# A change to a kernel

A Trainium2 kernel in Tile. Each change is traced through the code before it is run; then its result is given, and at the end why.

## The inputs

From the reference program:

~~~python
D_MODEL = 2048
BATCH = 1
SEQ = 512
DEPTH = 1
DEC_BATCH = 8
DEC_SEQ = 8
PAST_LEN = 1024
PAGE_SIZE = 128
N_RET_HEADS = 8
RET_DK = 128
RET_DV = 128
RET_CHUNK = 128
ROPE_BASE = 10000.0
N_DIFF_HEADS = 8
DIFF_D = 64
DIFF_DV = 2 * DIFF_D
Q_BLOCK = 128
N_BUCKETS = 32
MAX_EXACT = N_BUCKETS // 2
MAX_DISTANCE = 128
N_MEM = 256
N_XHEADS = 4
X_HEAD_DIM = 128
D_FF = -(-8 * D_MODEL // (3 * 256)) * 256
RMS_EPS = 1e-6
RET_W = N_RET_HEADS * RET_DV
DIFF_W = N_DIFF_HEADS * DIFF_DV
MIX_WIDTH = RET_W + DIFF_W
IN_COLS = (N_RET_HEADS * RET_DK, N_RET_HEADS * RET_DK, RET_W, RET_W,
           N_DIFF_HEADS * 2 * DIFF_D, N_DIFF_HEADS * 2 * DIFF_D, DIFF_W)
D_IN = sum(IN_COLS)
IN_SPLITS = tuple(int(v) for v in np.cumsum(IN_COLS)[:-1])
kernel_name = 'hymba_retention_diffattn_decoder_step'
~~~

The reference program's inputs, by name, type and shape:

~~~text
x_prompt: float32 [1, 512, 2048]
x_sample: float32 [8, 8, 2048]
cache_k: float32 [1, 80, 128, 8, 128]
cache_v: float32 [1, 80, 128, 8, 128]
state_ret: float32 [1, 8, 8, 128, 128]
cache_mem_k: float32 [1, 8, 256, 4, 128]
cache_mem_v: float32 [1, 8, 256, 4, 128]
page_table: int32 [8, 8]
mem_prompt: float32 [1, 256, 2048]
rel_bias: float32 [32, 8]
norm_pre_mix: float32 [1, 2048]
norm_post_mix: float32 [1, 2048]
norm_pre_x: float32 [1, 2048]
norm_post_x: float32 [1, 2048]
norm_pre_ffn: float32 [1, 2048]
norm_post_ffn: float32 [1, 2048]
norm_mem: float32 [1, 2048]
w_in: float32 [1, 2048, 7168]
w_out: float32 [1, 2048, 2048]
ret_gn: float32 [1, 1024]
diff_gn: float32 [1, 1024]
lam_q1: float32 [1, 64]
lam_k1: float32 [1, 64]
lam_q2: float32 [1, 64]
lam_k2: float32 [1, 64]
w_xq: float32 [1, 2048, 512]
w_xk: float32 [1, 2048, 512]
w_xv: float32 [1, 2048, 512]
w_xo: float32 [1, 512, 2048]
w_gate: float32 [1, 2048, 5632]
w_up: float32 [1, 2048, 5632]
w_down: float32 [1, 5632, 2048]
~~~

## The kernel

This version passes the check below. Parts that the changes do not touch are left out, as marked.

~~~python
import math
from contextlib import ExitStack
from types import SimpleNamespace
import numpy as np
import concourse.bacc as bacc
import concourse.bass as bass
import concourse.tile as tile
from concourse import mybir
from concourse._compat import with_exitstack
from concourse.bass_utils import run_bass_kernel_spmd
from concourse.masks import make_identity
F32 = mybir.dt.float32
# ... lines 13 to 20 left out
P = 128
D = 2048
KT = D // P
TP, NB, TS = 512, 8, 8
NS = NB * TS
T = TP + NS
HN = T // 2
# ... lines 28 to 30 left out
NMEM = 256
# ... lines 32 to 39 left out
GPM, GQM, GPX, GQX, GPF, GQF, GMEM, GRET, GDIF = 0, 16, 32, 48, 64, 80, 96, 112, 120
@with_exitstack
def step_kernel(ctx: ExitStack, tc: tile.TileContext, a: dict, o: dict):
    nc = tc.nc
    V, S, G, TE, SY = nc.vector, nc.scalar, nc.gpsimd, nc.tensor, nc.sync
    def act(out, in_, func, **kw):
        S.activation(out, in_, func, **kw)
    cp = ctx.enter_context(tc.tile_pool(name="cp", bufs=1))
    wp = ctx.enter_context(tc.tile_pool(name="wp", bufs=2))
    tg = ctx.enter_context(tc.tile_pool(name="tg", bufs=5))
    ap_ = ctx.enter_context(tc.tile_pool(name="acts", bufs=1))
    dp = ctx.enter_context(tc.tile_pool(name="dp", bufs=1, space=DRAM))
    ident = cp.tile([P, P], F32, name="ident")
    make_identity(nc, ident)
    ones = cp.tile([P, P], F32, name="ones")
    G.memset(ones, 1.0)
    epst = cp.tile([P, 1], F32, name="epst")
# ... lines 57 to 62 stand in the diff
    x2d = dp.tile([KT, P, T], F32, name="x2d")
    fd = dp.tile([FT - 8 * NFC, P, T], F32, name="fd")
    fo = dp.tile([NFC, 4, 7, P, T], F32, name="fo")
    def bank(name):
        return pa.tile([P, 512], F32, tag="a", name=name)
    def t576(name):
        return tg.tile([P, T], F32, tag="t576", name=name)
# ... lines 70 to 75 left out
    def wsplit(raw, name, n=1024):
        hi = wp.tile([P, 1024], F32R, tag="whi", name=f"wh_{name}")[:, :n]
        act(hi, raw, AF.Copy)
# ... lines 79 to 82 left out
    def wload(src, name, n=1024):
        return wsplit(wraw(src, name, n), name, n)
    def split(hi, lo, src, gain=None):
        if gain is None:
            act(hi, src, AF.Copy)
            V.tensor_tensor(lo, src, hi.bitcast(F32), ALU.subtract)
        else:
            act(hi, src, AF.Copy, scale=gain)
            V.scalar_tensor_tensor(lo, src, gain, hi.bitcast(F32), ALU.mult, ALU.subtract)
    def xhalves(hi, lo):
        return (hi[:, :HN], lo[:, :HN]), (hi[:, HN:], lo[:, HN:])
    def mm3(outs, w, x, start, stop):
        whi, wlo = w
        for i, (ws, xi) in enumerate(((whi, 0), (whi, 1), (wlo, 0))):
            for po, h in outs:
                TE.matmul(po, ws, x[h][xi], start=start and i == 0, stop=stop and i == 2)
    def dpair(name):
        t = pd.tile([P, 2, 512], F32, tag="d", name=name)
        outs = [(t[:, 0, :HN], 0), (t[:, 1, :HN], 1)]
        return outs, [(t[:, :, :HN], halves)]
    def apair(name, bk=None):
        t0, t1 = (bk or bank)(name + "a"), (bk or bank)(name + "b")
        outs = [(t0[:, :HN], 0), (t1[:, :HN], 1)]
        return outs, [(t0[:, :HN], lambda t: t[:, :HN]), (t1[:, :HN], lambda t: t[:, HN:T])]
    def gemm_block(src, xs, evac, name, order=None):
# ... lines 108 to 110 left out
        ws = None
        for i in range(nk):
            if i % 8 == 0:
                ws = wload(src[order[i] // 8], f"{name}_{i}")
            k = order[i]
            mm3(outs, (ws[0][:, k % 8, :], ws[1][:, k % 8, :]), xs[k], i == 0, i == nk - 1)
        evac(parts)
    def gemm_group(src, xs, evacs, name, order, prep, prs=None, pre=None, raw=None):
# ... lines 119 to 121 left out
        for c in range(KT // 2):
            ws = wload(src[c], f"{name}_{c}", nb * 2 * P)
# ... lines 124 to 126 left out
            for i in (2 * c, 2 * c + 1):
                k = order[i]
                for j in range(nb):
                    wi = 2 * j + i - 2 * c
                    mm3(prs[j][0], (ws[0][:, wi, :], ws[1][:, wi, :]), xs[k], i == 0, i == KT - 1)
# ... lines 132 to 138 left out
    def raw_evac(dst, parts, eng=0):
        for i, (ps, vw) in enumerate(parts):
            if i % 2 < eng:
                V.tensor_copy(vw(dst), ps)
            else:
                act(vw(dst), ps, AF.Copy)
    def bcast_rstd(accs, out, n, width, tag, bk=None, dve=True):
        accs = accs if isinstance(accs, list) else [accs]
        bk = bk or bank
        cw = next(c for c in (128, 96, 64) if width % c == 0)
        nch = width // cw
        pr = bk(f"{tag}_pr")
        for i in range(nch):
            for j, acc in enumerate(accs):
                TE.matmul(
                    pr[:cw, i : i + 1],
                    acc[:, i * cw : (i + 1) * cw],
                    ones[:, 0:1],
                    start=j == 0,
                    stop=j == len(accs) - 1,
                )
        r = cp.tile([P, 8], F32, tag="rsm", name=f"{tag}_r", bufs=2)
        act(r[:cw, :nch], pr[:cw, :nch], AF.Sqrt, scale=1.0 / n, bias=epst[:cw])
        V.reciprocal(r[:cw, :nch], r[:cw, :nch])
        if dve:
            V.tensor_tensor(
                out[:cw].rearrange("p (c j) -> p c j", j=cw),
                ident[:cw, :cw].unsqueeze(1).to_broadcast([cw, nch, cw]),
                r[:cw, :nch].unsqueeze(2).to_broadcast([cw, nch, cw]),
                ALU.mult,
            )
        else:
            for i in range(nch):
                act(out[:cw, i * cw : (i + 1) * cw], ident[:cw, :cw], AF.Copy, scale=r[:cw, i : i + 1])
        nh = (width + 511) // 512
        w = width // nh
        pbs = [bk(f"{tag}_ps{i}") for i in range(nh)]
        for i in range(nh):
            TE.matmul(pbs[i][:, :w], ones[:cw], out[:cw, i * w : (i + 1) * w], start=True, stop=True)
        for i in range(nh):
            o_ = out[:, i * w : (i + 1) * w]
            if i == nh - 1 and dve:
                V.tensor_copy(o_, pbs[i][:, :w])
            else:
                act(o_, pbs[i][:, :w], AF.Copy)
    SL = [f"ac{i}" for i in range(32)] + [f"sx{i}" for i in range(24)]
    spool = {}
    def slot(i, name, dtype=F32):
        pool = ap_ if i < 32 else spool["s2"]
        return pool.tile([P, T], dtype, tag=SL[i], name=name)
# ... lines 189 to 194 left out
    def opslot(op, st):
        return op * 8 + st
    O11, O2H, O2L, OAH, OAL, OBH, OBL = range(7)
# ... lines 198 to 201 left out
    def strassen_env(fp, fbank):
# ... lines 203 to 206 left out
        def w2(name):
            return fp.tile([P, 1024], F32, tag="wraw2", name=name, bufs=3)
# ... lines 209 to 215 left out
        def put_x(k, y, gain, b12=None):
# ... lines 217 to 226 left out
                p1 = hl(b12 or fp.tile([P, T], F32R, tag="b12", name=f"b12_{st}", bufs=2))
# ... lines 228 to 231 left out
        def build_t(st):
            b11, b12 = xgs[st][:, :HN], xgs[st][:, HN:]
            b21, b22 = xgs[st + 8][:, :HN], xgs[st + 8][:, HN:]
            ta = fp.tile([P, T], F32, tag="tt", name=f"ta{st}", bufs=2)
            tb = fp.tile([P, T], F32, tag="tt", name=f"tb{st}", bufs=2)
# ... lines 237 to 253 left out
        def strassen(b0, b1, nm, tfirst=False):
# ... lines 255 to 260 left out
            def prod(bk, w, op, first):
                for st in range(8):
                    for i, (wx, xi) in enumerate(((0, 0), (0, 1), (1, 0))):
                        TE.matmul(
# ... lines 265 to 269 left out
                            skip_group_check=True,
                        )
            def ctmp(name):
                return fp.tile([P, HN], F32, tag="ctmp", name=f"{name}{nm}", bufs=4)
# ... lines 274 to 289 left out
            def p2():
                prod(X, wsplit3(a12, f"p2{nm}"), O21, False)
                act(t0[:, :HN], X[:, :HN], AF.Copy)
# ... lines 293 to 306 left out
        return SimpleNamespace(ops=ops, hx=hx, w2=w2, put_x=put_x, build_t=build_t, strassen=strassen)
    with ExitStack() as pha:
# ... lines 309 to 314 left out
        kvd = dp.tile([NS, 8, 2 * P], F32, name="kvd")
        ph1 = pha.enter_context(ExitStack())
        spool["s2"] = ph1.enter_context(tc.tile_pool(name="s2a", bufs=1))
        fa = ph1.enter_context(tc.tile_pool(name="fa", bufs=1))
# ... lines 319 to 321 left out
        e1 = strassen_env(fa, fb1)
        acc = fa.tile([P, T], F32, name="acc0")
        def prep_x(k):
            xk = t576(f"x{k}")
            SY.dma_start(xk, a["xT"][k])
            e1.put_x(k, xk, gains[:, GPM + k : GPM + k + 1])
            if k == 0:
                act(acc, xk, AF.Square)
            else:
                act(xk, xk, AF.Square)
                V.tensor_tensor(acc, acc, xk, ALU.add)
        inr = [t576(f"inr{j}") for j in range(4)]
        gemm_group(
            a["w_in_g"],
            e1.hx,
# ... lines 337 to 343 left out
        for i in range(3):
            S.dma_start(rawd[i], inr[i])
        for st in range(8):
            e1.build_t(st)
# ... lines 348 to 352 left out
        TE.matmul(lps[:, :2], ones[:64], lamp, start=True, stop=True)
# ... lines 354 to 360 left out
        V.tensor_scalar(dgn, gains[:, GDIF : GDIF + 8], 1.0 - LAM_INIT, None, ALU.mult)
        pti = e1.w2("pti")[:, :64].bitcast(I32)
        SY.dma_start(pti, a["page_table"].to_broadcast([P, NB * NPG]))
        ptf = e1.w2("ptf")[:, :64]
# ... lines 365 to 368 left out
        V.tensor_copy(iof, io)
        idx = cA.tile([P, NB * NPG], U32, name="idx")
        V.tensor_scalar(idx, ptf, float(P), iof, ALU.mult, ALU.add)
        rb33 = cA.tile([33, 8], F32, name="rb33")
        SY.dma_start(rb33[:32], a["rel_bias"])
        G.memset(rb33[32:33, :], NEG)
        ohp = e1.w2("ohp")[:33, :BW]
# ... lines 376 to 381 stand in the diff
            TE.matmul(p0[:8], rb33, ohp[:, :512], start=True, stop=True)
            TE.matmul(p1[:8, : BW - 512], rb33, ohp[:, 512:], start=True, stop=True)
            act(row[:, :512], p0[:8], AF.Copy)
            act(row[:, 512:], p1[:8, : BW - 512], AF.Copy)
            SY.dma_start(br8d, row)
            for h in range(8):
                SY.dma_start(biasd[h], br8d[h : h + 1, :].to_broadcast([P, BW]))
        newm = cA.tile([P, 8], F32, name="newm")
        SY.dma_start(newm, a["newm"])
        selp = e1.w2("selp")[:, :128]
# ... lines 392 to 396 left out
        def gate_out(h, t):
            V.tensor_tensor(t, t, rstd, ALU.mult)
            act(t, t, AF.Silu)
            S.dma_start(gd[h], t)
        def fin_in(b, t):
            h = b % 8
            if b >= 48 or 40 <= b < 48:
                V.tensor_tensor(t, t, rstd, ALU.mult)
                S.dma_start(o["vT" if b >= 48 else "kT"][h], t)
            elif b >= 32:
                V.scalar_tensor_tensor(t, t, 0.125, rstd, ALU.mult, ALU.mult)
                S.dma_start(qd[h], t)
            elif b >= 24:
                gate_out(h, t)
            else:
                S.dma_start(rawd[RAW[b]], t)
        units = [(32 + h, 40 + h) for h in range(8)] + [(48 + 2 * i, 49 + 2 * i) for i in range(4)]
        units += [(25, 26), (27, 28), (4, 5), (6, 7)]
        for n, (b0, b1) in enumerate(units):
            steps = e1.strassen(a["w_in"][b0], a["w_in"][b1], f"in{n}")
            next(steps)
            if n == 0:
                bcast_rstd(acc, rstd, D, T, "rs0", fb1, dve=False)
                gate_out(0, inr[3])
# ... lines 421 to 426 stand in the diff
        pda = pha.enter_context(tc.tile_pool(name="pda", bufs=3, space=PSUM))
        paa = pha.enter_context(tc.tile_pool(name="paa", bufs=3, space=PSUM))
        pua = pha.enter_context(tc.tile_pool(name="pua", bufs=1, space=PSUM))
        pra = pha.enter_context(tc.tile_pool(name="pra", bufs=1, space=PSUM))
        def bank_a(name):
            return paa.tile([P, 512], F32, tag="a", name=name)
        def rbank(name):
            return pra.tile([P, 512], F32, tag="r", name=name)
        def half_block(src, xs, evac, name, order=NAT):
            ps = [None, None]
            NSP = 2
            for c in range(2):
# ... lines 439 to 442 left out
                for q in range(NSP):
                    n = 8 // NSP
                    sl = slice(q * n * P, (q + 1) * n * P)
                    split(hi[:, sl], lo[:, sl], raw[:, sl])
# ... lines 447 to 454 left out
        tA = pha.enter_context(tc.tile_pool(name="tA", bufs=2))
# ... lines 456 to 463 left out
        def kvt(name, w=1024):
            return tA.tile([P, 1024], F32, tag="kv", name=name, bufs=5)[:, :w]
        for st in range(8):
            t = t576(f"xh{st}")
            SY.dma_start(t[:, :HN], a["xT"][st][:, HN:])
            p1 = hl(slot(opslot(OAH, st), f"xh{st}", F32R))
            split(p1[0], p1[1], t[:, :HN], gains[:, GPM + st : GPM + st + 1])
            acts[st] = (e1.ops[O11][st], p1)
            acts[st + 8] = e1.hx[st + 8]
        qts = tA.tile([P, 8, NS], F32, name="qts", bufs=1)
        kts = tA.tile([P, 8, NS], F32, name="kts", bufs=1)
        vts = tA.tile([NS, 8, P], F32, name="vts", bufs=1)
        msb = tA.tile([P, 8, NS], F32, name="msb", bufs=1)
# ... lines 477 to 482 left out
        def prep_samples():
# ... lines 484 to 486 left out
            for g in range(2):
                pvs = sbank(f"vns{g}")
                for hh in range(4):
                    h = 4 * g + hh
                    SY.dma_start(msb[:, h, :], o["vT"][h][:, TP:])
                    TE.transpose(pvs[:NS, hh * P : (hh + 1) * P], msb[:, h, :], ident)
                V.tensor_copy(vts[:, 4 * g : 4 * g + 4, :].rearrange("p h v -> p (h v)"), pvs[:NS])
# ... lines 494 to 498 left out
        def prep_sample_bias():
# ... lines 500 to 507 left out
            for i in range(2):
# ... lines 509 to 511 left out
                V.tensor_tensor(
                    lt,
                    rb4.unsqueeze(2).to_broadcast([P, 8, 16]),
                    msel[:, i : i + 1, :].to_broadcast([P, 8, 16]),
# ... lines 516 to 534 left out
        def to_cols(on, nm, bk=None):
# ... lines 536 to 545 left out
        def diff_prompt(h):
# ... lines 547 to 562 left out
            pv = bank_a(f"vn{h}")
            for i in range(4):
                TE.transpose(pv[:, i * P : (i + 1) * P], v[:, i * P : (i + 1) * P], ident)
            vn = t512(f"vn{h}")
# ... lines 567 to 616 left out
        def sample_unit(b):
# ... lines 618 to 629 left out
            for c in range(2):
                ps = sbank(f"s{nm}_{c}")
                for c2 in range(4):
                    kc = kv_load(a["ck"], b * NPG + 4 * c + c2, f"k{nm}_{c}_{c2}")
                    for e in range(2):
                        for hp in range(4):
                            h = 2 * hp + e
                            TE.matmul(
# ... lines 638 to 642 left out
                                skip_group_check=True,
# ... lines 644 to 657 left out
            for e in range(2):
                for hp in range(4):
                    h = 2 * hp + e
                    TE.matmul(
# ... lines 662 to 666 left out
                        skip_group_check=True,
# ... lines 668 to 693 left out
            def ov(i, w, vals):
                for hp in range(4):
                    c0 = i * 64 + hp * 16
                    TE.matmul(
# ... lines 698 to 702 left out
                        skip_group_check=True,
# ... lines 704 to 769 left out
        def ret_head(h, q, k, v):
# ... lines 771 to 774 left out
            pk, pv = rbank(f"rkn{h}"), rbank(f"rvn{h}")
# ... lines 776 to 778 left out
            kn, vn = r512(f"rkn{h}"), r512(f"rvn{h}")
# ... lines 780 to 785 left out
            kvs = tA.tile([NS, 2 * P], F32, tag="kvs", name=f"kvs{h}", bufs=1)
# ... lines 787 to 848 left out
            for g in range(2):
                pg = pos[:, g * P : (g + 1) * P]
                s0 = tA.tile([P, 4, P], F32, tag="s0", name=f"s0_{h}_{g}", bufs=1)
                SY.dma_start(s0, a["state"][h][:, 4 * g : 4 * g + 4, :])
                TE.matmul(
# ... lines 854 to 858 left out
                    skip_group_check=True,
                )
                for j in range(4):
                    c0 = TP + 8 * (4 * g + j) - 24
                    TE.matmul(
# ... lines 864 to 868 left out
                        skip_group_check=True,
# ... lines 870 to 886 left out
            act(
# ... lines 888 to 890 left out
                scale=gcol,
            )
            return om
        def ret_gate(h, om):
# ... lines 895 to 906 left out
            S.dma_start(mixd[h], gt)
        prep_ret()
        for h in range(8):
# ... lines 910 to 918 left out
            elif h < 7:
                S.dma_start(omd[h - NGA], om)
        for h in range(NGA, 8):
            ret_gate(h, om)
    spool["s2"] = ctx.enter_context(tc.tile_pool(name="s2", bufs=1))
    y1 = ctx.enter_context(ExitStack())
    y1p = y1.enter_context(tc.tile_pool(name="y1", bufs=1))
    acc1 = y1p.tile([P, T], F32, name="acc1")
    rsb = y1p.tile([P, T], F32, name="rsb")
    ph2 = ExitStack()
    fb = ph2.enter_context(tc.tile_pool(name="fb", bufs=1))
    pf2 = ph2.enter_context(tc.tile_pool(name="pf2", bufs=8, space=PSUM))
    def fb2(name):
        return pf2.tile([P, 512], F32, tag="f", name=name)
    e3 = strassen_env(fb, fb2)
    def prep_mix(k):
        early = k % 8 == 0
        xg = t576(f"mxg{k}") if early else slot(opslot(OBH if k < 8 else OBL, k % 8), f"mxg{k}")
# ... lines 937 to 939 left out
    KO = list(range(KT - KEEP, KT)) + list(range(KT - KEEP))
    kept = {}
    def post_out(j, t):
        sq = acc1 if j == 0 else t576(f"osq{j}")
        act(sq, t, AF.Square)
        act(t, t, AF.Copy, scale=gains[:, GQM + j : GQM + j + 1])
        if j < KT - KEEP:
            S.dma_start(yd[j], t)
        else:
            kept[j] = t
        if j > 0:
            (V if j >= KT - 2 else G).tensor_tensor(acc1, acc1, sq, ALU.add)
    og = [t576(f"og{j}") for j in range(4)]
    gemm_group(
# ... lines 954 to 959 left out
        prs=[apair(f"wo{j}", fb2) for j in range(4)],
        raw=og,
    )
    for st in range(8):
# ... lines 964 to 966 left out
    for n in range(2, 8):
        steps = e3.strassen(a["w_out"][2 * n], a["w_out"][2 * n + 1], f"wo{n}", n == 7)
        next(steps)
        for i, t in enumerate(next(steps)):
            post_out(2 * n + i, t)
    xks = []
    for k in KO[:2]:
        t = t576("xk")
        SY.dma_start(t, a["xT"][k])
        xks.append(t)
    XS = [opslot(OAL, st) for st in range(8)] + [opslot(OBH, st) for st in range(8)]
    xr = []
    for k in range(KT):
        if k < KT - KEEP:
            t = slot(XS[k], f"xr{k}")
            SY.dma_start(t, yd[k])
# ... lines 983 to 989 stand in the diff
    pa = pctx.enter_context(tc.tile_pool(name="pa", bufs=3, space=PSUM))
    pu_ = pctx.enter_context(tc.tile_pool(name="pu", bufs=1, space=PSUM))
    m0 = ctx.enter_context(ExitStack())
    m0p = m0.enter_context(tc.tile_pool(name="m0", bufs=1))
    acc2 = m0p.tile([P, T], F32, name="acc2")
    def post_evac(dst, acc, g0):
        def mk(j):
            def f(parts):
                y = dst(j)
                sq = acc if j == 0 else t576(f"psq{g0}_{j}")
                for ps, vw in parts:
                    act(vw(sq), ps, AF.Square)
                for ps, vw in parts:
                    act(vw(y), ps, AF.Copy, scale=gains[:, g0 + j : g0 + j + 1])
                if j > 0:
# ... lines 1005 to 1045 stand in the diff
            SY.dma_start(t, src)
            V.tensor_tensor(y, y, t, ALU.add)
        else:
            G.dma_start(y, src, accum_op=ALU.add)
    def prep_b1(k):
        ym = xr[k]
        y = t576(f"ym{k}")
        V.tensor_tensor(y, ym, rsb, ALU.mult)
# ... lines 1054 to 1058 left out
        split(hi, lo, y, gains[:, GPX + k : GPX + k + 1])
        S.dma_start(x1d[k], y)
        if k == KO[0]:
            act(acc2, y, AF.Square)
        else:
            act(ym, y, AF.Square)
            V.tensor_tensor(acc2, acc2, ym, ALU.add)
    rsx = m0p.tile([P, T], F32, name="rsx")
    xqs = m0p.tile([P, XH, NS + 24], F32, name="xqs")
    G.memset(xqs[:, :, NS:], 0.0)
    xq = [None] * XH
    u0 = pu_.tile([P, 512], F32, tag="u", name="xq_u")
    a0 = bank("xq_3a")
    xprs = [dpair("xq_0"), dpair("xq_1"), apair("xq_2")]
    xprs.append(
# ... lines 1074 to 1080 left out
    def ev_xq_raw(h):
        def f(_):
            V.tensor_tensor(xq[h], xq[h], rsx, ALU.mult)
            V.tensor_copy(xqs[:, h, :NS], xq[h][:, TP:])
        return f
    gemm_group(
        a["w_xq_g"],
        acts,
        [ev_xq_raw(h) for h in range(XH)],
        "xq",
        KO,
        prep_b1,
        prs=xprs,
# ... lines 1094 to 1103 stand in the diff
        cti[0] += 1
        return slot(i, name)[:, :512]
    def ct(name):
        i = ctl[cti[1] % len(ctl)]
        cti[1] += 1
        return slot(i, name)[:, :512]
    oact, oxs = [], []
    for h in range(XH):
        hi = slot(opslot(h, 4), f"oh{h}", F32R)
        lo = slot(opslot(h, 5), f"ol{h}", F32R)
        oact.append((hi, lo))
        oxs.append(xhalves(hi, lo))
    xos = m0p.tile([P, XH, NS], F32, name="xos")
    SC = 128.0**-0.5
    def small2(name, w):
        return m0p.tile([P, 8], F32, tag="sm2", name=name, bufs=8)[:, :w]
    def softmax_rows(ps, pr, n, nm):
        nmx, sm = small2(f"m{nm}", n), small2(f"z{nm}", n)
        V.tensor_reduce(nmx, ps, AX.X, ALU.max, negate=True)
        V.tensor_scalar(nmx, nmx, SC, None, ALU.mult)
        for j in range(n):
            act(pr[j], ps[:, j, :], AF.Exp, scale=SC, bias=nmx[:, j : j + 1], accum_out=sm[:, j : j + 1])
        V.reciprocal(sm, sm)
        return sm
    def cross_sample(b0):
        nm = f"s{b0}"
        kcs, vcs = [], []
        for j in range(2):
            kk, vv = [], []
            for i in range(2):
                t = cl(f"xkc{b0 + j}_{i}")
                SY.dma_start(t, a["cmk"][b0 + j, i])
                kk.append(t)
            for i in range(2):
                t = cl(f"xvc{b0 + j}_{i}")
                SY.dma_start(t, a["cmv"][b0 + j, i])
                vv.append(t)
            kcs.append(kk)
            vcs.append(vv)
        ps = pu_.tile([P, 512], F32, tag="u", name=f"xss{b0}")
        for j in range(2):
            for hh in range(XH):
                TE.matmul(
                    ps[32 * hh : 32 * hh + 32, j * NMEM : (j + 1) * NMEM],
                    xqs[:, hh, 8 * (b0 + j) : 8 * (b0 + j) + 32],
                    kcs[j][hh // 2][:, (hh % 2) * NMEM : (hh % 2 + 1) * NMEM],
# ... lines 1150 to 1154 left out
        sm = softmax_rows(psv, [pr[:, j * NMEM : (j + 1) * NMEM] for j in range(2)], 2, nm)
        prv = pr.rearrange("p (j k) -> p j k", j=2)
        V.tensor_tensor(prv, prv, sm.unsqueeze(2).to_broadcast([P, 2, NMEM]), ALU.mult)
        pt = bank(f"yt{b0}")
        for i in range(4):
            TE.transpose(pt[:, i * P : (i + 1) * P], pr[:, i * P : (i + 1) * P], ident)
        ptb = ct(f"ypt{b0}")
        act(ptb, pt, AF.Copy)
        po = bank(f"yo{b0}")
# ... lines 1164 to 1173 left out
                    )
        ob = ct(f"yob{b0}")[:, : 2 * P]
        V.tensor_copy(ob, po[:, : 2 * P])
        pt2 = bank(f"yt2{b0}")
        for j in range(2):
            TE.transpose(pt2[:, j * P : (j + 1) * P], ob[:, j * P : (j + 1) * P], ident)
        V.tensor_copy(
# ... lines 1181 to 1208 stand in the diff
            TE.matmul(
                ps[:, qb // 2, (qb % 2) * NMEM : (qb % 2 + 1) * NMEM],
                xq[h][:, qb * P : (qb + 1) * P],
                mkT[h],
                start=True,
                stop=True,
            )
        psv = ps.rearrange("p a (b k) -> p (a b) k", b=2)
        prs = [ct(f"xp{h}_{i}") for i in range(2)]
        sm = softmax_rows(psv, [prs[j // 2][:, (j % 2) * NMEM : (j % 2 + 1) * NMEM] for j in range(4)], 4, f"p{h}")
        pt = [bank(f"xt{h}_{k}") for k in range(2)]
        for i in range(2):
            prv = prs[i].rearrange("p (j k) -> p j k", j=2)
            V.tensor_tensor(
                prv, prv, sm[:, 2 * i : 2 * i + 2].unsqueeze(2).to_broadcast([P, 2, NMEM]), ALU.mult
            )
            for j in range(2):
                for k in range(2):
                    qb = 2 * i + j
                    TE.transpose(
                        pt[k][:, qb * P : (qb + 1) * P], prs[i][:, j * NMEM + k * P : j * NMEM + (k + 1) * P], ident
                    )
        pts = [ct(f"xpt{h}_{k}") for k in range(2)]
        act(pts[0], pt[0], AF.Copy)
        V.tensor_copy(pts[1], pt[1])
        po = bank(f"xo{h}")
        for k in range(2):
            TE.matmul(po, mvn[h][:, k * P : (k + 1) * P], pts[k], start=k == 0, stop=k == 1)
# ... lines 1237 to 1264 stand in the diff
        split(oact[h][0][:, TP:], oact[h][1][:, TP:], xos[:, h, :])
    m0.close()
    y1.close()
    fp = ctx.enter_context(tc.tile_pool(name="fp", bufs=1))
    acc3 = fp.tile([P, T], F32, name="acc3")
    acc4 = fp.tile([P, T], F32, name="acc4")
    rsf = fp.tile([P, T], F32, name="rsf")
    def w2(name):
        return fp.tile([P, 1024], F32, tag="wraw2", name=name, bufs=3)
    yslot = {}
    free = [opslot(op, 7) for op in range(7)] + [opslot(op, 6) for op in range(7)]
    for st in range(6, -1, -1):
        for k in (st, st + 8):
            yslot[k] = free.pop(0)
    yx = [None] * KT
# ... lines 1280 to 1285 stand in the diff
        if j % 2 == 0:
            ws = wload(a["w_xo"][j // 2], f"xo{j}")
        for k in range(XH):
# ... lines 1289 to 1299 stand in the diff
        y = t576(f"ym2_{k}")
        V.tensor_tensor(y, ym, rsf, ALU.mult)
        add_dram(y, x1d[k], k in (0, 8))
        e2.put_x(k, y, gains[:, GPF + k : GPF + k + 1])
        S.dma_start(x2d[k], y)
        if k == 0:
            act(acc4, y, AF.Square)
        else:
            act(ym, y, AF.Square)
            V.tensor_tensor(acc4, acc4, ym, ALU.add)
    def store_ops(p, f0, f1):
        c, st = divmod(p, 4)
        if c == NFC:
            S.dma_start(fd[2 * st], f0)
            S.dma_start(fd[2 * st + 1], f1)
            return
        def stage(name):
            return fp.tile([P, T], F32R, tag="b12", name=f"{name}_{p}", bufs=2)
        b11, b12, b21, b22 = f0[:, :HN], f0[:, HN:], f1[:, :HN], f1[:, HN:]
        ta = fp.tile([P, T], F32, tag="tt", name=f"fta{p}", bufs=2)
        tb = fp.tile([P, T], F32, tag="tt", name=f"ftb{p}", bufs=2)
        V.tensor_tensor(ta[:, :HN], b12, b11, ALU.subtract)
        V.tensor_tensor(ta[:, HN:], b22, ta[:, :HN], ALU.subtract)
        V.tensor_tensor(tb[:, :HN], b22, b12, ALU.subtract)
        V.tensor_tensor(tb[:, HN:], b21, ta[:, HN:], ALU.subtract)
        t = stage("s11")
        split(t[:, :HN], t[:, HN:], b11)
        S.dma_start(fo[c, st, 0], t.bitcast(F32))
        for e, src in ((1, f1), (3, ta), (5, tb)):
            hi, lo = stage(f"sh{e}"), stage(f"sl{e}")
            split(hi, lo, src)
            for i, x in enumerate((hi, lo)):
                S.dma_start(
# ... lines 1333 to 1335 left out
    g4 = [apair(f"gu{j}", fbank) for j in range(4)]
    gut = [t576(f"gu{j}") for j in range(4)]
    def ev_gate(i):
        def f(_):
            V.tensor_tensor(gut[2 * i], gut[2 * i], rsf, ALU.mult)
            act(gut[2 * i], gut[2 * i], AF.Silu)
        return f
    def ev_up(i):
        def f(_):
            u = gut[2 * i + 1]
            V.tensor_tensor(u, u, rsf, ALU.mult)
# ... lines 1347 to 1358 left out
    for st in range(8):
        e2.build_t(st)
    for p in range(1, FT // 2):
# ... lines 1362 to 1364 left out
        if p == 1:
            bcast_rstd(acc4, rsf, D, T, "rsf", fbank, dve=False)
# ... lines 1367 to 1370 left out
        for t in gs:
            V.tensor_tensor(t, t, rsf, ALU.mult)
# ... lines 1373 to 1376 left out
        for i in range(2):
            V.tensor_tensor(us[i], us[i], rsf, ALU.mult)
            V.tensor_tensor(us[i], us[i], gs[i], ALU.mult)
        store_ops(p, us[0], us[1])
    ORD = [O11, OAH, OAL, OBH, OBL, O2H, O2L]
    sfree = [opslot(op, st) for op in ORD for st in range(8)]
# ... lines 1383 to 1413 left out
        pool, tag, bufs = wtags[turn[0] % 6]
# ... lines 1415 to 1423 left out
    def down_unit(c, p, ops, sl=None):
# ... lines 1425 to 1438 left out
        def wx(raw, i):
# ... lines 1440 to 1448 left out
        def prod(bk, w, e, start):
            for st in range(4):
                for i, (wi, xi) in enumerate(((0, 0), (0, 1), (1, 0))):
                    TE.matmul(
# ... lines 1453 to 1457 left out
                        skip_group_check=True,
# ... lines 1459 to 1500 left out
    held = iter(ea[8:24])
    def w2r(name):
        return fp.tile([P, 1024], F32R, tag="wraw2", name=name, bufs=3)
# ... lines 1504 to 1546 left out
    for h in range(2):
        hs = cols[h]
        n = hs.stop - hs.start
        for j in range(KT):
# ... lines 1551 to 1554 left out
            pb = fbank(f"dl{h}_{j}")
# ... lines 1556 to 1567 left out
def _consts():
# ... lines 1569 to 1594 left out
    c["bdm"] = (np.arange(64)[:, None] % 32 // 8 == np.arange(4)[None, :]).astype(f4)
# ... lines 1596 to 1609 left out
    c["oh_s"] = ohs.reshape(2, 128, 136)
    ms = np.zeros((4, 32, 2, 16), f4)
    for t in range(8):
        for m in range(2):
            ms[t % 4, :, t // 4, m * 8 + t] = 1.0
    c["msel"] = ms.reshape(128, 2, 16)
# ... lines 1616 to 1626 left out
def _wblocks(w, rows=8):
    k, n = w.shape
    return np.ascontiguousarray(
        w.reshape(k // (rows * P), rows, P, n // P, P).transpose(3, 0, 2, 1, 4)
    )
def _wgroup(ws, order):
    w = np.stack([v.reshape(KT, P, P)[order] for v in ws])
    nb = len(ws)
    return np.ascontiguousarray(
        w.reshape(nb, KT // 2, 2, P, P).transpose(1, 3, 0, 2, 4).reshape(KT // 2, P, nb * 2, P)
    )
def kernel(**inp):
    n = {k: np.asarray(v) for k, v in inp.items()}
    perm = np.concatenate([np.arange(0, 128, 2), np.arange(1, 128, 2)])
    A = {}
    x = np.concatenate([n["x_prompt"][0], n["x_sample"].reshape(NS, D)], 0)
    A["xT"] = np.ascontiguousarray(x.T.reshape(KT, P, T))
    A["memT"] = np.ascontiguousarray(n["mem_prompt"][0].T.reshape(KT, P, NMEM))
    cols = []
    for nm in ("norm_pre_mix", "norm_post_mix", "norm_pre_x", "norm_post_x", "norm_pre_ffn", "norm_post_ffn", "norm_mem"):
        cols.append(n[nm][0].reshape(KT, P).T)
    cols.append(n["ret_gn"][0].reshape(8, P).T)
    cols.append(n["diff_gn"][0].reshape(8, P).T)
    A["gains"] = np.ascontiguousarray(np.concatenate(cols, 1))
    A["lam"] = np.ascontiguousarray(np.stack([n[k][0] for k in ("lam_q1", "lam_q2", "lam_k1", "lam_k2")], 1))
    A["page_table"] = np.ascontiguousarray(n["page_table"].reshape(1, NB * NPG))
    A["rel_bias"] = n["rel_bias"]
    A["rel_bias4"] = np.tile(n["rel_bias"], (4, 1))
    w = n["w_in"][0]
    pc = np.arange(w.shape[1])
    pc[:2048] = (np.arange(16)[:, None] * 128 + perm[None, :]).reshape(-1)
    w = w[:, pc]
    A["w_in"] = _wblocks(w)
    nat = list(range(KT))
    so = [k for s in range(8) for k in (s, s + 8)]
    A["w_in_g"] = _wgroup([w[:, j * P : (j + 1) * P] for j in (0, 8, 16, 24)], so)
    wo = n["w_out"][0]
    A["w_out_g"] = _wgroup([wo[:, j * P : (j + 1) * P] for j in range(4)], so)
    wq = n["w_xq"][0]
    A["w_xq_g"] = _wgroup([wq[:, j * P : (j + 1) * P] for j in range(4)], nat[14:] + nat[:14])
    wg, wu = n["w_gate"][0], n["w_up"][0]
# ... lines 1668 to 1675 stand in the diff
        n["w_xo"][0].reshape(4, P, 8, 2, P).transpose(2, 1, 3, 0, 4).reshape(8, P, 8, P)
    )
    wd = n["w_down"][0].reshape(FT, P, KT, P)
    A["w_down"] = np.ascontiguousarray(
        wd[: 8 * NFC].reshape(NFC, 4, 2, P, KT, P).transpose(0, 4, 3, 2, 1, 5).reshape(NFC, KT, P, 8, P)
    )
    A["w_down_l"] = np.ascontiguousarray(
        wd[8 * NFC :].reshape(4, P, 8, 2, P).transpose(2, 1, 3, 0, 4).reshape(8, P, 1024)
    )
    A["ck"] = np.ascontiguousarray(n["cache_k"][0].transpose(0, 3, 2, 1)).reshape(NPHYS * P, 1024)
    A["cv"] = np.ascontiguousarray(n["cache_v"][0]).reshape(NPHYS * P, 1024)
    A["state"] = np.ascontiguousarray(n["state_ret"][0][:, :, perm, :].transpose(1, 2, 0, 3))
    A["cmk"] = np.ascontiguousarray(
        n["cache_mem_k"][0].reshape(NB, NMEM, 2, 2, P).transpose(0, 2, 4, 3, 1).reshape(NB, 2, P, 512)
    )
    A["cmv"] = np.ascontiguousarray(n["cache_mem_v"][0].reshape(NB, 2, P, XH * P))
    A.update(_consts())
    outs = {
        "yT": (KT, P, T),
# ... lines 1695 to 1697 left out
        "rets": (8, P, NB, P),
        "memT": (8, P, NMEM),
    }
    nc = bacc.Bacc("TRN2", target_bir_lowering=False, num_devices=1)
    aps = {k: nc.dram_tensor(k, v.shape, mybir.dt.from_np(v.dtype), kind="ExternalInput").ap() for k, v in A.items()}
# ... lines 1703 to 1705 left out
    res = run_bass_kernel_spmd(nc, [A], core_ids=[0]).results[0]
    R = {k: np.asarray(res["o_" + k]) for k in outs}
    y = R["yT"].reshape(D, T).T
# ... lines 1709 to 1712 left out
    rs = R["rets"][:, inv].transpose(2, 0, 1, 3)
    mt = R["memT"].transpose(2, 0, 1)
    ac = np.ascontiguousarray
    return (
        ac(y[:TP])[None],
        ac(y[TP:]).reshape(NB, TS, D),
# ... lines 1719 to 1721 left out
        ac(mt[:, :4])[None, None],
        ac(mt[:, 4:])[None, None],
        ac(kt[TP:]).reshape(1, NB, TS, 8, P),
        ac(vt[TP:]).reshape(1, NB, TS, 8, P),
        ac(rs)[None],
    )
~~~

## The check

Each version is built for the chip and then run in the instruction-level simulator with its race detector on. The run must end, and the outputs must be finite and agree with the reference within bounds. A version can fail by a data race, a semaphore race, a deadlock, NaN or inf, wrong values, a read of memory that it has not written, or a refusal by the build. The simulator fills memory that was never written with NaN and refuses most reads of bytes that still belong to an earlier tile. Tile gives a tile its slot at its first write; tiles of one tag take their slots in the order in which the code first writes them, while other ready work may be reordered; a deadlock over slots is found when the kernel is built. The race detector takes semaphore waits and drains, with what follows from them, as order. Queue order serves between TensorE's matmuls and transposes, except in the row-tile case below; on another engine it does not order a compute instruction's write after an earlier compute instruction's read, whatever the distance. It also counts as data races, when nothing orders them, two engines on one PSUM bank and 32-partition quadrant, reads included; two matmuls from different row tiles of one tiling mode into one bank and quadrant; and two Pool instructions in which different Q7 cores both read or both write the same 16 partitions, the cores being counted from each operand's start partition. A wait on an engine's compute instruction covers its earlier compute instructions. Most reads of SBUF or PSUM bytes last written under another tensor's name are refused, padding included.

## Change 1, to the kernel above

~~~diff
--- before.py
+++ after.py
@@ -57,6 +57,7 @@
     G.memset(epst, EPS)
     gains = cp.tile([P, 128], F32, name="gains")
     SY.dma_start(gains, a["gains"])
+    mstd = cp.tile([P, 2], F32, name="mstd")
     mixd = dp.tile([KT, P, T], F32, name="mixd")
     x1d = dp.tile([KT, P, T], F32, name="x1d")
     yd = dp.tile([KT, P, T], F32, name="yd")
@@ -376,6 +377,16 @@
         SY.dma_start(ohp, a["oh_p"])
         biasd = [dp.tile([P, BW], F32, name=f"biasd{h}") for h in range(8)]
         br8d = dp.tile([8, BW], F32, name="br8d")
+        def prep_mem_sums():
+            ms = fa.tile([P, 4], F32, name="ms")
+            for i in range(4):
+                t = e1.w2(f"mn{i}")
+                SY.dma_start(t, a["memN"][i // 2][:, (i % 2) * 1024 : (i % 2 + 1) * 1024])
+                act(t, t, AF.Square, accum_out=ms[:, i : i + 1])
+            msv = ms.rearrange("p (i c) -> p i c", c=2)
+            V.tensor_tensor(mstd, msv[:, :, 0], msv[:, :, 1], ALU.add)
+            act(mstd, mstd, AF.Sqrt, scale=1.0 / D, bias=epst)
+            V.reciprocal(mstd, mstd)
         def prep_bias():
             row = e1.w2("brow")[:8, :BW]
             p0, p1 = fb1("bp0"), fb1("bp1")
@@ -421,6 +432,8 @@
             ts = next(steps)
             if n == 1:
                 prep_bias()
+            if n == 2:
+                prep_mem_sums()
             for b, t in zip((b0, b1), ts):
                 fin_in(b, t)
         ph1.close()
@@ -983,7 +996,41 @@
         else:
             t = kept[k]
         xr.append(t)
-    bcast_rstd(acc1, rsb, D, T, "rsb1", fb2)
+    kraw = [slot(opslot(OBH, 6 + i), f"kraw{i}")[:, :512] for i in range(2)]
+    kb = [fb2(f"memk{i}") for i in range(2)]
+    mact = [None] * KT
+    def mem_split(k, mt, t):
+        mhl = t[:, : 2 * NMEM].rearrange("p (i n) -> p i n", i=2)
+        split(mhl[:, 0, :], mhl[:, 1, :], mt, gains[:, GMEM + k : GMEM + k + 1])
+        mact[k] = ((mhl[:, 0, :], mhl[:, 1, :]),)
+    def mem_k_chunk(c):
+        ws = wload(a["w_mem_g"][c], f"memk{c}")
+        for k in (2 * c, 2 * c + 1):
+            mt = y1p.tile([P, NMEM], F32, tag="mt", name=f"mt{k}", bufs=2)
+            SY.dma_start(mt, a["memT"][k])
+            if k < 8:
+                t = fb.tile([P, T], F32R, tag=("b12", "tt")[k % 2], name=f"mhl{k}", bufs=2)
+            else:
+                t = slot(opslot(OBL, k % 8), f"mhl{k}", F32R)
+            mem_split(k, mt, t)
+        for k in (2 * c, 2 * c + 1):
+            for j in range(4):
+                wi = 2 * j + k % 2
+                for i, (wx, xi) in enumerate(((0, 0), (0, 1), (1, 0))):
+                    TE.matmul(
+                        kb[j // 2][:, (j % 2) * NMEM : (j % 2 + 1) * NMEM],
+                        ws[wx][:, wi, :],
+                        mact[k][0][xi],
+                        start=k == 0 and i == 0 and j % 2 == 0,
+                        stop=k == KT - 1 and i == 2,
+                        skip_group_check=True,
+                    )
+    for c in range(KT // 2):
+        if c == 2:
+            bcast_rstd(acc1, rsb, D, T, "rsb1", fb2)
+        mem_k_chunk(c)
+    for i in range(2):
+        act(kraw[i], kb[i], AF.Copy)
     ph2.close()
     pctx = ctx.enter_context(ExitStack())
     pd = pctx.enter_context(tc.tile_pool(name="pd", bufs=2, space=PSUM))
@@ -1005,41 +1052,44 @@
                     V.tensor_tensor(acc, acc, sq, ALU.add)
             return f
         return mk
-    macc = m0p.tile([P, NMEM], F32, name="macc")
     mrs = m0p.tile([P, NMEM], F32, name="mrs")
-    mact = []
     def prep_mem():
-        for k in range(KT):
-            mt = slot(opslot(OBL, k % 8), f"mt{k}")
-            SY.dma_start(mt[:, :NMEM], a["memT"][k])
-            mhl = slot(XS[k], f"mhl{k}", F32R)[:, : 2 * NMEM].rearrange("p (i n) -> p i n", i=2)
-            split(mhl[:, 0, :], mhl[:, 1, :], mt[:, :NMEM], gains[:, GMEM + k : GMEM + k + 1])
-            mact.append(((mhl[:, 0, :], mhl[:, 1, :]),))
-            if k == 0:
-                act(macc, mt[:, :NMEM], AF.Square)
-            else:
-                act(mt[:, NMEM : 2 * NMEM], mt[:, :NMEM], AF.Square)
-                V.tensor_tensor(macc, macc, mt[:, NMEM : 2 * NMEM], ALU.add)
+        for k in range(8):
+            mt = slot(XS[8 + k % 6], f"mtv{k}")[:, :NMEM]
+            SY.dma_start(mt, a["memT"][k])
+            mem_split(k, mt, slot(XS[k], f"mhlv{k}", F32R))
     mkT, mvn = [], []
+    def mem_k():
+        V.tensor_tensor(
+            mrs.rearrange("p (c j) -> p c j", c=2),
+            ident.unsqueeze(1).to_broadcast([P, 2, P]),
+            mstd.unsqueeze(2).to_broadcast([P, 2, P]),
+            ALU.mult,
+        )
+        pb = bank("mrs_ps")
+        TE.matmul(pb[:, :NMEM], ones, mrs, start=True, stop=True)
+        act(mrs, pb[:, :NMEM], AF.Copy)
+        for j in range(4):
+            t = m0p.tile([P, NMEM], F32, tag=f"mk{j}", name=f"mkv{j}")
+            V.tensor_tensor(t, kraw[j // 2][:, (j % 2) * NMEM : (j % 2 + 1) * NMEM], mrs, ALU.mult)
+            S.dma_start(o["memT"][j], t)
+            mkT.append(t)
     def mem_block(j):
         po = pd.tile([P, 2, 512], F32, tag="d", name=f"mem{j}")[:, 0, :NMEM]
         for kh in range(2):
-            ws = wload(a["w_mem"][j, kh], f"mem{j}_{kh}")
+            ws = wload(a["w_mem"][j - 4, kh], f"mem{j}_{kh}")
             for k8 in range(8):
                 k = kh * 8 + k8
                 mm3([(po, 0)], (ws[0][:, k8, :], ws[1][:, k8, :]), mact[k], k == 0, k == KT - 1)
-        t = m0p.tile([P, NMEM], F32, tag=f"mk{j}" if j < 4 else "mvt", name=f"mkv{j}")
+        t = m0p.tile([P, NMEM], F32, tag="mvt", name=f"mkv{j}")
         V.tensor_tensor(t, po, mrs, ALU.mult)
         S.dma_start(o["memT"][j], t)
-        if j < 4:
-            mkT.append(t)
-        else:
-            pv = bank(f"mvt{j}")
-            for i in range(2):
-                TE.transpose(pv[:, i * P : (i + 1) * P], t[:, i * P : (i + 1) * P], ident)
-            vn = m0p.tile([P, NMEM], F32, name=f"mvn{j}")
-            act(vn, pv[:, :NMEM], AF.Copy)
-            mvn.append(vn)
+        pv = bank(f"mvt{j}")
+        for i in range(2):
+            TE.transpose(pv[:, i * P : (i + 1) * P], t[:, i * P : (i + 1) * P], ident)
+        vn = m0p.tile([P, NMEM], F32, name=f"mvn{j}")
+        act(vn, pv[:, :NMEM], AF.Copy)
+        mvn.append(vn)
     def add_dram(y, src, direct):
         if direct:
             t = t576("xk")
@@ -1094,10 +1144,10 @@
         pre=lambda: bcast_rstd(acc2, rsx, D, T, "rsx"),
         raw=xq,
     )
+    mem_k()
     prep_mem()
-    bcast_rstd(macc, mrs, D, NMEM, "mrs")
     ctl = [opslot(op, st) for st in (1, 2, 3, 6) for op in range(4)]
-    cll = [opslot(op, st) for st in (0, 7) for op in range(4)] + [opslot(OBL, st) for st in range(8)]
+    cll = [opslot(op, st) for st in (0, 7) for op in range(4)] + [opslot(OBH, st) for st in range(6)]
     cti = [0, 0]
     def cl(name):
         i = cll[cti[0] % len(cll)]
@@ -1181,28 +1231,6 @@
             xos[:, :, 8 * b0 : 8 * b0 + 16].rearrange("p h (j t) -> p j h t", j=2),
             pt2[:, : 2 * P].rearrange("p (j h t) -> p j h t", j=2, h=XH)[:, :, :, 0:8],
         )
-    bdm = m0p.tile([NS, NB // 2], F32, name="bdm")
-    SY.dma_start(bdm, a["bdm"])
-    def state_update(h):
-        kv = m0p.tile([NS, 2 * P], F32, tag="kvs", name=f"kvs{h}", bufs=2)
-        SY.dma_start(kv, kvd[:, h, :])
-        s0 = m0p.tile([P, NB * P], F32, tag="s0", name=f"s0_{h}", bufs=2)
-        SY.dma_start(s0, a["state"][h].rearrange("p b v -> p (b v)"))
-        vbd = m0p.tile([NS, 512], F32, tag="vbd", name=f"vbd{h}", bufs=2)
-        V.tensor_tensor(
-            vbd.rearrange("p (b v) -> p b v", b=4),
-            kv[:, P:].unsqueeze(1).to_broadcast([NS, 4, P]),
-            bdm.unsqueeze(2).to_broadcast([NS, 4, P]),
-            ALU.mult,
-        )
-        pu = pd.tile([P, 2, 512], F32, tag="d", name=f"ru{h}")
-        for g in range(2):
-            rows = slice(32 * g, 32 * g + 32)
-            TE.matmul(pu[:, g, :], kv[rows, :P], vbd[rows], start=True, stop=True)
-        V.scalar_tensor_tensor(
-            s0, s0, (1.0 - 2.0 ** (-5.0 - h)) ** 8, pu.rearrange("p g n -> p (g n)"), ALU.mult, ALU.add
-        )
-        S.dma_start(o["rets"][h].rearrange("p b v -> p (b v)"), s0)
     def cross_prompt(h):
         ps = pd.tile([P, 2, 512], F32, tag="d", name=f"xs{h}")
         for qb in range(4):
@@ -1237,28 +1265,16 @@
         split(oact[h][0][:, :TP], oact[h][1][:, :TP], po)
     cross_sample(0)
     cross_sample(2)
-    mem_block(0)
     mem_block(4)
     cross_prompt(0)
-    state_update(0)
     cross_sample(4)
-    mem_block(1)
-    state_update(1)
     mem_block(5)
     cross_prompt(1)
-    state_update(2)
     cross_sample(6)
-    mem_block(2)
-    state_update(3)
     mem_block(6)
     cross_prompt(2)
-    state_update(4)
-    mem_block(3)
-    state_update(5)
     mem_block(7)
     cross_prompt(3)
-    state_update(6)
-    state_update(7)
     dsq = m0p.tile([P, 1], F32, name="dsq")
     act(dsq, epst, AF.Sqrt)
     for h in range(XH):
@@ -1280,6 +1296,30 @@
     def ydst(j):
         yx[j] = slot(yslot[j], f"yx{j}") if j in yslot else w2(f"yx{j}")[:, :T]
         return yx[j]
+    RS0 = [opslot(op, st) for st in (1, 2, 3) for op in range(5)] + [opslot(OAL, 4)]
+    kvt2 = [None]
+    bdm = fp.tile([NS, NB // 2], F32, name="bdm")
+    SY.dma_start(bdm, a["bdm"])
+    def state_update(h, bk):
+        if h % 2 == 0:
+            kvt2[0] = slot(opslot(OBL, h // 2), f"kvs{h}")[:NS, :512].rearrange("p (h c) -> p h c", h=2)
+            SY.dma_start(kvt2[0], kvd[:, h : h + 2, :])
+        kv = kvt2[0][:, h % 2, :]
+        vbd = slot(opslot(OBH, h % 4), f"vbd{h}")[:NS, :512]
+        V.tensor_tensor(
+            vbd.rearrange("p (b v) -> p b v", b=4),
+            kv[:, P:].unsqueeze(1).to_broadcast([NS, 4, P]),
+            bdm.unsqueeze(2).to_broadcast([NS, 4, P]),
+            ALU.mult,
+        )
+        for g in range(2):
+            s0 = slot(RS0[2 * h + g], f"s0_{h}_{g}")[:, :512]
+            SY.dma_start(s0, a["state"][h][:, 4 * g : 4 * g + 4, :].rearrange("p b v -> p (b v)"))
+            rows = slice(32 * g, 32 * g + 32)
+            pu = bk(f"ru{h}_{g}")
+            TE.matmul(pu, kv[rows, :P], vbd[rows], start=True, stop=True)
+            V.scalar_tensor_tensor(s0, s0, (1.0 - 2.0 ** (-5.0 - h)) ** 8, pu, ALU.mult, ALU.add)
+            S.dma_start(o["rets"][h][:, 4 * g : 4 * g + 4, :].rearrange("p b v -> p (b v)"), s0)
     mk = post_evac(ydst, acc3, GQX)
     for j in range(KT):
         outs, parts = dpair(f"xo_{j}")
@@ -1289,11 +1329,20 @@
             i = (j % 2) * 4 + k
             mm3(outs, (ws[0][:, i, :], ws[1][:, i, :]), oxs[k], k == 0, k == XH - 1)
         mk(j)(parts)
+        if j in (4, 7, 10, 13):
+            state_update((j - 4) // 3, bank)
     pctx.close()
     pf = ctx.enter_context(tc.tile_pool(name="pf", bufs=8, space=PSUM))
     def fbank(name):
         return pf.tile([P, 512], F32, tag="f", name=name)
-    bcast_rstd(acc3, rsf, D, T, "rsb2", fbank)
+    def fbank_ru(name):
+        if name == "rsb2_ps0":
+            state_update(4, fbank)
+            state_update(5, fbank)
+        return fbank(name)
+    bcast_rstd(acc3, rsf, D, T, "rsb2", fbank_ru)
+    state_update(6, fbank)
+    state_update(7, fbank)
     e2 = strassen_env(fp, fbank)
     def prep_b2(k):
         ym = yx[k]
@@ -1668,8 +1717,11 @@
     A["w_gu_g"] = _wgroup(
         [wg[:, :P], wu[:, :P], wg[:, P : 2 * P], wu[:, P : 2 * P]], so
     )
+    wk = n["w_xk"][0]
+    A["w_mem_g"] = _wgroup([wk[:, j * P : (j + 1) * P] for j in range(4)], nat)
+    A["memN"] = np.ascontiguousarray(n["mem_prompt"][0].reshape(2, P, D))
     A["w_out"] = _wblocks(n["w_out"][0])
-    A["w_mem"] = _wblocks(np.concatenate([n["w_xk"][0], n["w_xv"][0]], 1))
+    A["w_mem"] = _wblocks(n["w_xv"][0])
     A["w_gate"] = _wblocks(n["w_gate"][0])
     A["w_up"] = _wblocks(n["w_up"][0])
     A["w_xo"] = np.ascontiguousarray(
~~~

### Trace

1. Hunks in order.
- New `mstd` [128,2] in `cp`.
- `prep_mem_sums`: tile `ms`, four `wraw2` tiles (bufs=3), writes `mstd`; called at `n == 2`.
- `bcast_rstd` "rsb1" moves inside a loop of eight `mem_k_chunk` calls. New: `kraw` (slots 46, 47), `kb` (two `pf2` banks), `mt` (bufs=2), `mhl{k}` in tags `b12`/`tt` of `fb` for k<8 and slots 48..55 for k≥8.
- `macc` goes; `prep_mem` rebuilds `mact[0..7]` in slots 32..39, staging in 40..45; `mem_k` builds `mrs` and `mkT`; `mem_block` keeps j=4..7 with index `j - 4`.
- `cll` swaps slots 48..55 for 40..45.
- `state_update` moves to phase `fp`, using slots 48..51, 40..43, `RS0`, and banks from `pa`/`pf`.
- Host: `w_mem_g`, `memN`, `w_mem` from `w_xv` alone.

2. `prep_mem_sums`. `memN[i // 2]` has token `(i//2)*128 + p` on partition p. `ms` columns 0,1 are the two halves of D for token block 0, and columns 2,3 for block 1. `msv[:, :, 0] + msv[:, :, 1]` gives one sum per block, so `mstd[p, c]` belongs to token c*128+p. Both inputs start on partition 0. Could `mn3` block on three `wraw2` slots? Each `mn{i}` is released after its own Square, so one free slot is enough. Tiles held across the Strassen yield lie in lines left out. The ScalarE write and the VectorE `reciprocal` on `mstd` are tracked on the tile.

3. Accumulation flags on `kb`. Each bank holds two groups, at columns 0..255 and 256..511. For k=0, j=0, i=0, `start` is true and the bits of bank `kb[0]` clear on all four quadrants. For j=1, i=0, `start` is false because of `j % 2 == 0`; columns 256..511 have clear bits and are overwritten. j=2 starts `kb[1]` in the same way. Every later matmul adds. The Trainium skill, "PSUM — Partial Sum Buffer", names this idiom: one first flag per bank and disjoint columns. It warns that a second first flag in the bank would drop a partial sum. The "rsb1" matmuls at c=2 write other `fb2` tiles, so other banks, and no such flag lands in `kb`. `pf2` holds 2 + 1 + 2 = 5 of 8 banks.

4. Weight index. `_wgroup` lays out `[chunk, P, nb*2, P]` with index `2*j + parity`, and `nat` puts k = 2c + parity. `wi = 2 * j + k % 2` matches for c=0 (k=0,1; wi 0..7) and for c=7 (k=14,15). Each chunk is 8×128 = 1024 wide, the default `n` of `wload`.

5. Tags `b12` and `tt`, bufs=2 each. c=0 writes mhl0 (b12) and mhl1 (tt); c=1 takes the second slots; c=2 waits on the matmuls of c=0, which depend on nothing later. The shape [P,T] at 4 bytes equals the existing tiles, so `fb` does not grow. The `mt` tiles are released after `split`. `y1p` gains 2×1024 B; no total can be formed from the printed lines.

6. Slots 46, 47 and 48..55 before `ph2.close()`. `XS[8..13]` = 40..45 hold `xr` when KEEP is 2; `nat[14:] + nat[:14]` agrees with that value. Slots 46, 47 and 48..55 earlier held `mxg` tiles and Strassen operands, whose printed readers come before this loop. `kraw[i]` is written over `[:, :512]` by `act(kraw[i], kb[i], AF.Copy)` and read over the same columns.

7. Does anything between the K loop and `mem_block` need slots 46..55? `mact[8..15]` hold 48..55 until `mem_block(7)`, and `kraw` holds 46, 47 until `mem_k`. The `hi, lo` tiles of `prep_b1` are allocated in lines 1054 to 1058, which are left out, as is the allocation of `xq`. The printed users are `xr` (32..45), the tiles of `prep_mem` (32..45), `ctl` (ops 0..3), `oact` and `cll`. The new `cll` is {0,8,16,24,7,15,23,31,40..45}, with 48..55 removed, so `cl` never asks for a slot that `mact[8..15]` holds.

8. `prep_mem` and `cl` on slots 40..45. k=0..5 stage in 40..45; k=6,7 reuse 40 and 41 after their splits. `mhlv{k}` take 32..39, released by the `xr` readers in `prep_b1`. `cl` calls 0..7 (`cross_sample(0)`) take the low slots. Calls 8..13 take 40..45 after the `mtv` tiles, calls 14 and 15 wrap to slots 0 and 8, whose readers lie in `cross_sample(0)`. Later calls need only tiles of earlier samples. Within one call, eight tiles out of 14 slots are distinct.

9. `mem_k`. The product writes `mrs[p, c*128+j] = ident[p,j]*mstd[p,c]`. The ones matmul sums over p and gives `mstd[j,c]` at column c*128+j on every partition: token order matches `memT`. The ScalarE overwrite of `mrs` follows the matmul through `pb`. `kraw[j // 2]` at half `j % 2` is head j, so `mkT` gets four entries before `cross_prompt(0)`. The removed "mrs" block carried waits on `macc` and its own banks. `mem_block(4..7)` reads `w_mem[0..3]`, the four column blocks of `w_xv`; `mvn[h]` is appended before `cross_prompt(h)`.

10. Slots of `state_update`. `free` starts as 7,15,…,55, then 6,14,…,54, all 14 given to `yx`. `oact` holds 4,5,12,13,20,21,28,29. `RS0` = 1,9,17,25,33, 2,10,18,26,34, 3,11,19,27,35, 36: 16 entries, and index 2*7+1 = 15 is the last. `kvs` use 48..51 and `vbd` 40..43. None meets `yx` or `oact`. `vbd4` reuses slot 40 after the two matmuls of h=0. The earlier owners of 33..36 and 48..51 are released at `mem_block(7)`.

11. Values and order. j=4,7,10,13 give h=0..3; "rsb2_ps0" is requested once and gives h=4,5; then come 6 and 7. Odd h reads `kvt2[0][:, 1, :]`, filled by the DMA of `kvd[:, h : h + 2, :]` at h−1, which writes all 512 columns on 64 partitions. For g, rows 32g..32g+31 carry batches 4g..4g+3, matching `state[h][:, 4g:4g+4]` and the mask `% 32 // 8`.

12. Row tiles in PSUM. The g=0 and g=1 matmuls come from different row tiles. Each has its own tile `ru{h}_{g}`; two live tiles never share a bank. Reuse of a bank waits for the VectorE reader, which waited on the earlier matmul, so semaphores give the order. `pa` has 3 banks and `pf` 8. Inside "rsb2", `pr` is already read before the nested calls. `scalar_tensor_tensor` has one PSUM input, within the limit of one that the same skill page sets.

13. Weighing. No printed line yields a certain fault. What stays open: SBUF growth in `y1p` during `ph2`, and possible claims on slots 46..55 from omitted lines, which would show as a build deadlock. The riskiest new access is the shared-bank accumulation into `kb`, closed by `start=k == 0 and i == 0 and j % 2 == 0`. The version is expected to pass.

Verdict before the run: it passes the check (chance of passing: 70 in 100).

### Result

The version passed the check. It also gave the right result on a Trainium2 chip.

## Why change 1 passed

A near version deadlocked:

~~~text
DeadlockException: Deadlock detected!
Tile xkc2_0_14472 (needed by I-14473, InstDMACopy from kernel.py::1185) is waiting for a slot of tag 'sx16' of pool 's2' (bufs=1); all of that tag's slots are held by mhl8_13538.
Tile xkc2_1_14474 (needed by I-14475, InstDMACopy from kernel.py::1185) is waiting for a slot of tag 'sx17' of pool 's2' (bufs=1); all of that tag's slots are held by mhl9_13543.
Tile xvc2_0_14476 (needed by I-14477, InstDMACopy from kernel.py::1189) is waiting for a slot of tag 'sx18' of pool 's2' (bufs=1); all of that tag's slots are held by mhl10_13578.
[cut]
~~~

From that version to this one:

~~~diff
--- before.py
+++ after.py
@@ -1022,5 +1022,5 @@
                         ws[wx][:, wi, :],
                         mact[k][0][xi],
-                        start=k == 0 and i == 0,
+                        start=k == 0 and i == 0 and j % 2 == 0,
                         stop=k == KT - 1 and i == 2,
                         skip_group_check=True,
@@ -1148,5 +1148,5 @@
     prep_mem()
     ctl = [opslot(op, st) for st in (1, 2, 3, 6) for op in range(4)]
-    cll = [opslot(op, st) for st in (0, 7) for op in range(4)] + [opslot(OBL, st) for st in range(8)]
+    cll = [opslot(op, st) for st in (0, 7) for op in range(4)] + [opslot(OBH, st) for st in range(6)]
     cti = [0, 0]
     def cl(name):
~~~

The tightest place is slots 48..55 (tags `sx16`..`sx23`). `mem_k_chunk` puts `mhl8`..`mhl15` there with `slot(opslot(OBL, k % 8), f"mhl{k}", F32R)`. `prep_mem` rebuilds only `mact[0..7]`, so these tiles stay live until the matmuls of `mem_block(7)`.

In the near version `cll` ended in `opslot(OBL, st)`. `cross_sample(0)` takes the eight low slots. The first loads of `cross_sample(2)` (`xkc2_0`, `xkc2_1`, `xvc2_0`) then ask for 48, 49 and 50, which the message shows held by `mhl8`, `mhl9` and `mhl10` in pool `s2` with bufs=1. The rule comes from the code and the message: a one-slot tag frees only after its tile's last reader, and here the last readers, in `mem_block(4)` to `mem_block(7)`, are written after `cross_sample(2)`. The message is cut before the cycle closes. The printed code offers one way to close it: the transposes of `mem_block(4)` write `bank(f"mvt{j}")`, whose tag "a" is first written in code order, so they come after the banks of `cross_sample(2)`, which need the blocked loads. Until then `mkv4` holds the one slot of tag "mvt", so `mem_block(5)` cannot evacuate its `pd` slot, and `mem_block(7)` is not reached.

The earlier kernel had the same `cll` line, but its OBL slots held only the staging tiles `mt{k}`, read inside `prep_mem`.

`[opslot(OBH, st) for st in range(6)]` moves these loads to 40..45, whose `mtv{k}` tiles end at their `split`.

The `start` hunk is a separate matter: without `j % 2 == 0`, a second first flag clears the bank's bits (the Trainium skill, "PSUM — Partial Sum Buffer"); not run alone.

The trace in hindsight. Step 7 decided it: `mact[8..15]` hold 48..55 until `mem_block(7)`, and the new `cll` leaves those slots out; step 8 confirmed that 40..45 come free after the `mtv` splits. Step 13 named `kb` as the riskiest access, while the near run failed on `cll`; the near version also lacked `j % 2 == 0`, which this version has.

Steps 2, 6 and 7 rested on left-out lines (Strassen tiles across the yield, the value of KEEP, the `hi, lo` and `xq` allocations); step 5 formed no SBUF total. The pass settles both doubts of step 13: the space sufficed, and omitted lines make no blocking claim on slots 46..55.

To carry over. When a change makes tiles in one-slot tags live longer, list every rotating slot list that names those tags and check that none of them is asked for by a tile that is written before the long-lived tile's last reader and on which that reader depends, for example by data, by the first-write order of a tag or, as with `mkv4` here, through a slot that another tile still holds.
